# A change to a kernel

A Trainium2 kernel in raw Bass. Each change is traced through the code before it is run; then its result is given, and at the end why.

## The inputs

From the reference program:

~~~python
D_MODEL = 2048
BATCH = 1
SEQ = 256
DEPTH = 1
MIX_WIDTH = D_MODEL
DIFF_WIDTH = MIX_WIDTH // 2
MLA_WIDTH = MIX_WIDTH - DIFF_WIDTH
DH_DIFF = 64
DV_DIFF = 2 * DH_DIFF
H_DIFF = DIFF_WIDTH // DV_DIFF
QK_NOPE = 128
QK_ROPE = 64
QK_HEAD = QK_NOPE + QK_ROPE
V_MLA = 128
H_MLA = MLA_WIDTH // V_MLA
Q_LORA = 512
KV_LORA = 256
ROPE_THETA = 10000.0
D_FF = ((8 * D_MODEL + 3 * 256 - 1) // (3 * 256)) * 256
REL_BUCKETS = 32
REL_MAX_DIST = 128
Q_BLOCK = 128
EPS = 1e-6
Q_DIFF_COLS = H_DIFF * 2 * DH_DIFF
K_DIFF_COLS = H_DIFF * 2 * DH_DIFF
V_DIFF_COLS = H_DIFF * DV_DIFF
IN_COLS = Q_DIFF_COLS + K_DIFF_COLS + V_DIFF_COLS + Q_LORA + KV_LORA + QK_ROPE
MIX_WIDTH_2 = D_MODEL
GROUP_WIDTH = MIX_WIDTH_2 // 4
HEAD_DIM = 128
N_HEADS_PER_MIXER = GROUP_WIDTH // HEAD_DIM
CHUNK = 128
SHORT_CONV = 3
CONFORMER_CONV = 31
POOL_WINDOWS = (2, 4, 8, 16)
POOL_GROUP = GROUP_WIDTH // len(POOL_WINDOWS)
D_FF_2 = ((8 * D_MODEL // 3 + 255) // 256) * 256
PLE_DIM = 256
def setup_inputs(seed=0):
    out = dict(first_inputs(seed))
    for name, value in second_inputs(seed + 1).items():
        if name != "x":
            out[name + "_2"] = value
    return out
def setup_inputs(seed=0):
    import zlib
    import numpy as np
    out = dict(_drawn_inputs(seed))
    spreads = {}
    factors = {'g_norm1': 8.0,
     'g_q_diff': 8.0,
     'g_k_diff': 8.0,
     'lambda_vecs': 8.0,
     'g_subln': 24.021,
     'g_q_a': 8.0,
     'g_kv_a': 8.0,
     'g_q_mla': 8.0,
     'g_k_mla': 8.0,
     'g_norm2': 7.48,
     'sgu_ln_g_2': 49.6,
     'sgu_ln_b_2': 200.0,
     'sgu_b_2': 37.192,
     'cf_conv_b_2': 86.373,
     'cf_ln_g_2': 200.0,
     'cf_ln_b_2': 200.0,
     'norm_ple_g_2': 200.0,
     'norm_mix_g_2': 5.242,
     'pool_w_2': 3.689,
     'pool_scale_2': 8.0,
     'norm_ffn_g_2': 8.0,
     'p_2': 8.0,
     'w_ple_gate_2': 8.0,
     'w_ple_proj_2': 8.0}
    for name, (base, spread) in spreads.items():
        noise = np.random.default_rng([zlib.crc32(name.encode()), seed]).standard_normal(out[name].shape)
        drawn = base * np.exp(spread * noise) if base else spread * noise
        out[name] = __import__('jax').numpy.asarray(drawn.astype(out[name].dtype))
    for name, factor in factors.items():
        out[name] = (out[name] * factor).astype(out[name].dtype)
    return out
~~~

## The kernel

This version passes the check below. Parts that the changes do not touch are left out, as marked.

~~~python
import math
from contextlib import ExitStack
import concourse.bass as bass
import numpy as np
from concourse import mybir
F32 = mybir.dt.float32
F32R = mybir.dt.float32r
I32 = mybir.dt.int32
ALU = mybir.AluOpType
ACT = mybir.ActivationFunctionType
AX = mybir.AxisListType
P = 128
# ... lines 13 to 17 left out
PK = 2
UP = KT // PK
DFF = 5632
FFN_STEPS = DFF // NW
RAW, SPLIT = 6, 3
# ... lines 23 to 51 left out
    exact = half // 2
    n = np.abs(rel)
    large = exact + (np.log(np.maximum(n, 1).astype(np.float32) / np.float32(exact))
                     / np.float32(math.log(REL_MAX_DIST / exact)) * np.float32(half - exact)).astype(np.int32)
    bucket = np.where(rel > 0, half, 0) + np.where(n < exact, n, np.minimum(large, half - 1))
    bucket[2 * S - 1] = 0
    return bucket
def rope_tables():
    inv = (1.0 / (np.float32(10000.0) ** (np.arange(0, ROPE, 2, dtype=np.float32) / np.float32(ROPE)))).astype(np.float32)
    ang = np.arange(S, dtype=np.float32)[:, None] * inv[None, :]
    return np.concatenate([np.cos(ang), np.sin(ang)], axis=1).astype(np.float32)
def pool_matrices():
    s, t = np.arange(S)[:, None], np.arange(S)[None, :]
    out = []
    for w in POOL_WINDOWS:
        inside = ((s <= t) & (s > t - w)).astype(np.float64)
        out.append(inside / np.minimum(t + 1, w) - (s == t))
    return np.stack(out, axis=1).astype(np.float32)
def stages():
    sizes = (("in1", 8 * UP), ("q_b", 3 * 2), ("kv_b", 4), ("out1", 4 * UP),
             ("ffn1", FFN_STEPS * (2 * UP + 4 * 2)), ("in2", 8 * UP), ("out2", 4 * UP),
             ("ffn2", FFN_STEPS * (2 * UP + 4 * 2)), ("ple_g", 4 * UP))
    first, n = {}, 0
    for name, size in sizes:
        first[name] = n
        n += size
    return first, n
FIRST, PIECES = stages()
LO_DVE = FIRST["ffn1"] + AHEAD
LO_MIX, LO_POOL, LO_PLE = FIRST["in2"] + 6, FIRST["ffn2"] + UP, FIRST["ple_g"] + 6
LOW_RANGES = ((LO_DVE, True), (LO_MIX, False), (LO_POOL, True), (LO_PLE, False),
              (PIECES, True))
FFN_PIECES = FFN_STEPS * (2 * UP + 4 * 2)
FFN_HI = 6
CONVENTIONAL = [(part, j) for part in (0, 1) for j in range(2, UP)]
STEP_ORDER = [("c", 0), ("b11", 0), ("c", 1), ("sum_u", 0), ("sum_v", 0), ("b22", 0), ("c", 2), ("sum_w", 0), ("b21", 0), ("c", 3),
              ("sum_z", 0)] + [("c", k) for k in range(4, len(CONVENTIONAL))]
STEP_PIECES = [item for item in STEP_ORDER if item[0] not in ("sum_u", "sum_w", "sum_z")]
M_C0, M_B11, M_C1, M_V, M_B22, M_C2, M_B21, M_C3 = range(8)
LOW_FIRST = M_C3 + 1
GATE_END = 1 + STEP_PIECES.index(("c", UP - 3))
TURN_AFTER = ("c", 4)
SUMS = {"sum_u": 0, "sum_w": 1, "sum_z": 2}
def step_source(m):
    kind, k = STEP_PIECES[m]
    return {"c": CONVENTIONAL[k], "b11": (0, 2 * k), "sum_v": (1, 2 * k), "b22": (1, 2 * k + 1), "b21": (0, 2 * k + 1)}[kind]
def ffn_first(p):
    return next((FIRST[name] for name in ("ffn1", "ffn2") if FIRST[name] <= p < FIRST[name] + FFN_PIECES), None)
def hi_free(p):
# ... lines 101 to 115 stand in the diff
IN1_WOVEN = 3
IN1_BANKS = (0, 2, 4, 2, 0, 2, 0, 2)
LAT_TAIL = 832 - NW
def in1_piece(p):
    if p < UP * IN1_WOVEN:
        return p % IN1_WOVEN, p // IN1_WOVEN
    return p // UP, p % UP
def in1_end(r):
    return 1 + max(p for p in range(8 * UP) if in1_piece(p)[0] == r)
def in1_width(p):
    return LAT_TAIL if in1_piece(p)[0] == 1 else NW
IN2_ORDER = (5, 6, 7, 0, 1, 2, 4, 3)
N_SMALL = 3
N_OUT1, N_OUT2 = 23, 35
N_PLE = 19
MIX_ORDER = (3, 0, 1, 2)
LATE, LATE_TILES = 1, 4
MIX_TILES = [4 * g + k for g in MIX_ORDER for k in range(4)]
OUT2_PIECES = [(u, j) for first, end in ((0, 4), (4, 6), (6, 8)) for u in (0, 1) for j in range(first, end)] + \
    [(u, j) for u in (2, 3) for j in range(UP)]
OUT2_ENDS = (14, 16, 24, 32)
LEAD = 4
AUX = {"cols": (2, 9, 10, 11, 12, 13, 14, 15, 19, 20), "cq": 16, "ckv": 18, "mix1": 21, "gate": 29, "p": 33, "gate2": (34, 35, 40, 41), "h2": (36, 37, 38, 39, 42, 43, 44, 45), "in2": 46, "conf": 54, "pool": 57, "pool_w": 59, "su": 65, "ffn2": 71, "ple": 79}
OPERANDS = {"h1": 0, "cq": 8, "ckv": 10, "mix1": 11, "p": 19, "h2": 20, "in2": 28, "ffn2": 36, "ple": 44}
def aux_bank(b):
    if b in AUX["cols"][:EIGHTHS]:
        return 6
    return 4 + b % (3 if b < AUX["mix1"] else 4)
def aux_before(b):
    return next((k for k in range(b - 1, -1, -1) if aux_bank(k) == aux_bank(b)), None)
def build(nc, io):
    with ExitStack() as ctx:
        def sem(name):
            return ctx.enter_context(nc.semaphore(name))
        base = 16512
        def at(name, kb, shape, dt=F32):
            return nc.alloc_sbuf_tensor_at(name, shape, dt, offset=base + int(kb * 1024))
        x = at("x", 0, [P, TT, D])
        y = at("y", 16, [P, TT, D])
        raw = at("raw", 32, [P, RAW, PK, NW])
        w_lo = at("w_lo", 32, [P, RAW, PK, NW], F32R)
        w_hi = at("w_hi", 56, [P, SPLIT, PK, NW], F32R)
        fm_hi = at("fm_hi", 68, [P, KT, S], F32R)
        fm_lo = at("fm_lo", 84, [P, KT, S], F32R)
        fm_t = at("fm_t", 84, [P, KT, S])
        gate = at("gate", 100, [P, D])
        c_wide = at("c_wide", 100, [P, KT, 32])
        half_rows = at("half_rows", 102, [P, 2, NW])
        folded = at("folded", 189, [P, D])
# ... lines 165 to 259 left out
        def hi_tile(p):
            f = ffn_first(p)
            if f is None:
                return w_hi[:, p % SPLIT, :, :]
            k = (p - f) % FFN_HI
            return w_hi[:, (f + k) % SPLIT, :, :] if k < SPLIT else w_hi_more[k - SPLIT][:, :, :]
# ... lines 266 to 270 left out
        raw_landed = [sem(f"raw_landed{i}") for i in range(RAW)]
        hi_ready, lo_ready, pieces_used = sem("hi_ready"), sem("lo_ready"), sem("pieces_used")
        ada_landed = [sem(f"ada_landed{i}") for i in range(ADA)]
        ada_used, rows_ready, c_ready, ada_folded = sem("ada_used"), sem("rows_ready"), sem("c_ready"), sem("ada_folded")
        gated, h1_ready, lo_dve = sem("gated"), sem("h1_ready"), sem("lo_dve")
# ... lines 276 to 309 left out
        form_summed, form_hi, form_lo, form_used = sem("form_summed"), sem("form_hi"), sem("form_lo"), sem("form_used")
# ... lines 311 to 316 left out
        def sp_block2(sp, piece):
            def units(name, view, order):
                for n, u in enumerate(order):
                    for j in range(UP):
                        p = FIRST[name] + n * UP + j
                        if name == "in2" and (n, j) == (0, RAW):
# ... lines 323 to 328 left out
                        piece(p, p % RAW, view, j, u)
            units("in2", io["w_in_2"], IN2_ORDER)
            for n, (u, j) in enumerate(OUT2_PIECES):
                p = FIRST["out2"] + n
                piece(p, p % RAW, io["w_out_2"], MIX_TILES[j * PK] // PK, u)
# ... lines 334 to 338 left out
            sp.wait_ge(pieces_used, FIRST["ffn2"] + FFN_PIECES)
# ... lines 340 to 348 left out
        def sp_ffn(sp, piece, name, g_view, u_view, d_view, between=None):
            f = FIRST[name]
            for m in range(2 * UP):
                if m == RAW and between:
                    between()
                piece(f + m, (f + m) % RAW, (g_view, u_view)[m // UP], m % UP, 0)
            with sp.Fori(0, FFN_STEPS - 1) as i:
                for m in range(24):
                    p = i * 24 + f + 16 + m
                    slot = (f + 16 + m) % RAW
# ... lines 359 to 364 left out
            for d in range(8):
                p = f + 16 + 24 * (FFN_STEPS - 1) + d
                piece(p, p % RAW, d_view, (FFN_STEPS - 1) * 2 + d % 2, d // 2)
# ... lines 368 to 374 left out
        def _(sp):
            def piece(p, slot, view, j, u, width=NW):
                if not isinstance(p, int) or p >= RAW:
                    sp.wait_ge(pieces_used, p - RAW + 1)
                sp.dma_start(raw[:, slot, :, 0:width], weight_tile(view, u, j, width)).then_inc(raw_landed[slot], 16)
            def weights(p):
                if p < FIRST["q_b"]:
                    r, j = in1_piece(p)
                    u, width = IN1_ORDER[r], in1_width(p)
                    piece(p, p % RAW, io["w_in"], j, u, width)
                elif p < FIRST["kv_b"]:
                    u, j = (p - FIRST["q_b"]) // 2, (p - FIRST["q_b"]) % 2
                    piece(p, p % RAW, io["w_q_b"], j, u)
                elif p < FIRST["out1"]:
                    u = p - FIRST["kv_b"]
                    piece(p, p % RAW, io["w_kv_b"], 0, u)
                else:
                    u, j = (p - FIRST["out1"]) // UP, (p - FIRST["out1"]) % UP
                    piece(p, p % RAW, io["w_out"], j, u)
# ... lines 394 to 411 left out
            for p in range(FIRST["out1"] + RAW):
# ... lines 413 to 436 left out
            for m in range(RAW, 4 * UP):
# ... lines 438 to 449 left out
        def act_block2(env, operand_hi, squares_x, operand_while):
# ... lines 451 to 547 left out
            act_ffn(env, "ffn2", FFN_STEPS, operand_while)
# ... lines 549 to 570 left out
            def scaled(t, first, end):
                act.activation(result[:, t, first:end], result[:, t, first:end], ACT.Copy, scale=x_rstd[:, t:t + 1]).then_inc(last_act, 1)
# ... lines 573 to 580 left out
        def act_ffn(env, name, done, operand_while):
            act, split, splits, split_body = env
            f = FIRST[name]
            a, before = f + 2 * UP, FFN_STEPS - 1 if done else 0
# ... lines 585 to 598 left out
            def sum_hi(i, k, summed):
                act.wait_ge(form_summed, i * 4 + 4 * before + summed)
                act.activation(sum_w_hi[k][:, :, :], sum_raw[k][:, :, :], ACT.Copy).then_inc(form_hi, 1)
            def forms(i):
                split_body(i, a, 24, (M_C0, M_B11))
                sum_hi(i, 0, 1)
                split_body(i, a, 24, (M_C1,))
                act.wait_ge(form_summed, i * 4 + 4 * before + 2)
                split_body(i, a, 24, (M_V, M_B22, M_C2))
                act.wait_ge(pieces_used, i * 24 + a + M_B11 + 1)
# ... lines 609 to 611 left out
                split_body(i, a, 24, (M_B21, M_C3))
# ... lines 613 to 622 left out
            with act.Fori(0, FFN_STEPS - 2) as i:
                split_body(i, a, 24, range(LOW_FIRST, 14))
# ... lines 625 to 629 left out
            i = FFN_STEPS - 2
            split_body(i, a, 24, range(LOW_FIRST, 14))
# ... lines 632 to 637 left out
            p = a + 24 * (FFN_STEPS - 1)
# ... lines 639 to 644 left out
        def _(act):
            def split(p, like, rounds, width=NW):
                slot = like % RAW
# ... lines 648 to 650 left out
                act.activation(hi_tile(like)[:, :, 0:width], raw[:, slot, :, 0:width], ACT.Copy).then_inc(hi_ready, 1)
            def splits(a, b, width=NW):
                for p in range(a, min(b, PIECES)):
                    split(p, p, 16 * (p // RAW + 1), width)
            def split_body(i, a, body, which):
                for m in which:
                    p = a + m
                    split(i * body + p, p, i * (16 * (body // RAW)) + 16 * (p // RAW + 1))
            def operand_hi(dst, gain, banks, first_bank, start=0, shift=None):
                for k in range(start, banks):
# ... lines 661 to 663 left out
                    for kt in (2 * k, 2 * k + 1):
                        src, scale = bank[:, kt % 2 * S:(kt % 2 + 1) * S], gain[:, kt:kt + 1]
                        if shift is None:
# ... lines 667 to 670 left out
            def squares_x(before, u):
                act.wait_ge(x_cols, before + u + 1)
# ... lines 673 to 676 left out
            def operand_while(p, unit_pieces, before, bank, gain, late=True, ahead=0):
                if not ahead:
                    splits(p + AHEAD, p + 2 * unit_pieces + AHEAD)
                for u in range(4):
                    squares_x(before, u)
# ... lines 682 to 709 left out
            def part_splits(a, b):
                for p in range(a, b):
                    split(p, p, 16 * (p // RAW + 1), in1_width(p) if p < FIRST["q_b"] else NW)
# ... lines 713 to 833 left out
                        if p < f - 3:
                            embedding_hi(p - 98 - AHEAD)
                    embedding_hi(2)
                    embedding_hi(3)
                cols = slice(u * NW, (u + 1) * NW)
                for t in range(TT):
                    if u == 3 and t == 1:
                        splits(f, f + 1)
                    act.wait_ge(x_ready, u + 1 + (t if u == 3 else 0))
                    last = act.activation(y[:, t, cols], x[:, t, cols], ACT.Square, accum_out=x_sq[:, 4 * t + u:4 * t + u + 1])
                last.then_inc(sumsq_act, 1)
                if u == 1:
                    operand_hi(p_hi, unit_gain, 1, AUX["p"])
            def embedding_unit(u):
                act.wait_ge(emb_summed, u + 1)
                act.wait_ge(unit_read, N_PLE + u)
                for t in range(TT):
                    last = act.activation(emb_first[:, t, u * NW:(u + 1) * NW], ps[:, 2 * ((N_PLE + u) % 2) + t, :], ACT.Copy, scale=0.5)
                last.then_inc(unit_read, 1)
            act.wait_ge(rstd_ready, 2)
            scale_second(0)
            scale_second(1)
            embedding_unit(0)
            embedding_unit(1)
            operand_hi(fm_hi, gain2, 2, AUX["h2"], shift=shift2)
            embedding_unit(2)
            splits(f + 1, f + 2)
            operand_hi(fm_hi, gain2, 4, AUX["h2"], 2, shift2)
            embedding_unit(3)
            splits(f + 2, f + 3)
            scale_second(2)
            scale_second(3)
            splits(f + AHEAD, f + AHEAD + 1)
            operand_hi(fm_hi, gain2, 6, AUX["h2"], 4, shift2)
            splits(f + AHEAD + 1, f + AHEAD + 2)
            operand_hi(fm_hi, gain2, 8, AUX["h2"], 6, shift2)
            splits(f + AHEAD + 2, f + 2 * AHEAD)
            act_ffn(act_ffn_env, "ffn1", 0, operand_while)
            act_block2(act_ffn_env, operand_hi, squares_x, operand_while)
        def pool_block2(pool, rests, rest_loop):
            rests(FIRST["in2"] + AHEAD, LO_MIX)
            pool.wait_ge(block2_landed, 5 * 16)
            pool.affine_select(out=sgu_rows[:, :, :], in_=sgu_rows[:, :, :], compare_op=ALU.is_ge, fill=0.0, base=0,
                               pattern=[[0, 4], [-1, P]], channel_multiplier=1).then_inc(sgu_masked, 1)
            pool.wait_ge(part_hi, 5)
            pool.wait_ge(part_lo, 2)
            pool.tensor_tensor(mix_lo[:, 4:8, :], part[:, 0, :, :], mix_hi[:, 4:8, :], ALU.subtract).then_inc(part_lo, 1)
            pool_ffn(rests, rest_loop, pool, "ffn2", LO_POOL - FIRST["ffn2"], True)
            rests(FIRST["ple_g"] + AHEAD, LO_PLE)
# ... lines 883 to 895 stand in the diff
        def _(pool):
            def mla_operands():
                half, steps = ROPE // 2, [0]
                def stepped(ins):
                    steps[0] += 1
                    ins.then_inc(mla_step, 1)
                    pool.wait_ge(mla_step, steps[0])
                def rope_gains(g):
                    cos, sin = cs[:, :, 0:half], cs[:, :, half:ROPE]
                    g1 = g[:, 0:half].unsqueeze(1).to_broadcast([P, TT, half])
                    g2 = g[:, half:ROPE].unsqueeze(1).to_broadcast([P, TT, half])
                    for k, (a, b) in enumerate(((cos, g1), (sin, g2), (cos, g2), (sin, g1))):
                        last = pool.tensor_tensor(turn[:, k, :, 0:half], a, b, ALU.mult)
                    stepped(last)
                def spread(width, t):
                    return rstd[:, 16 + 8 * t:24 + 8 * t].unsqueeze(2).to_broadcast([P, HEADS, width])
                pool.wait_ge(mla_rstd, 1)
                rope_gains(gk_rope)
                rt = rope_t[:, :, 0:TT * half].rearrange("p a (t c) -> p a t c", t=TT)
                k1, k2 = lat[:, :, 768:768 + half], lat[:, :, 768 + half:832]
                for o, (a, b, op) in enumerate((((k1, 0), (k2, 1), ALU.subtract), ((k2, 2), (k1, 3), ALU.add))):
                    pool.tensor_tensor(rt[:, 0], a[0], turn[:, a[1], :, 0:half], ALU.mult)
                    stepped(pool.tensor_tensor(rt[:, 1], b[0], turn[:, b[1], :, 0:half], ALU.mult))
                    stepped(pool.tensor_tensor(rope_k[:, :, o * half:(o + 1) * half], rt[:, 0], rt[:, 1], op))
                rope_gains(gq_rope)
                for t in range(TT):
                    pool.tensor_tensor(k_pe[:, t, :, :], rope_k[:, t, :].unsqueeze(1).to_broadcast([P, HEADS, ROPE]),
                                       spread(ROPE, t), ALU.mult)
                    pool.tensor_tensor(kv_mla[:, t, :, 0:NOPE], kv_mla[:, t, :, 0:NOPE], spread(NOPE, t), ALU.mult)
                rt = rope_t[:, :, :].rearrange("p a (h c) -> p a h c", h=HEADS)
                for t in range(TT):
                    x1, x2 = q_mla[:, t, :, NOPE:NOPE + half], q_mla[:, t, :, NOPE + half:QK]
                    for o, (a, b, op) in enumerate((((x1, 0), (x2, 1), ALU.subtract), ((x2, 2), (x1, 3), ALU.add))):
                        pool.tensor_tensor(rt[:, 0], a[0], turn[:, a[1], t, 0:half].unsqueeze(1).to_broadcast([P, HEADS, half]), ALU.mult)
                        stepped(pool.tensor_tensor(rt[:, 1], b[0], turn[:, b[1], t, 0:half].unsqueeze(1).to_broadcast([P, HEADS, half]),
                                                   ALU.mult))
                        stepped(pool.tensor_tensor(q_pe[:, t, :, o * half:(o + 1) * half], rt[:, 0], rt[:, 1], op))
                pool.sem_inc(mla_ready, 1)
            def rest(p, like, width=NW):
                slot = like % RAW
                pool.wait_ge(hi_ready, p + 1)
                pool.tensor_tensor(w_lo[:, slot, :, 0:width], raw[:, slot, :, 0:width], hi_tile(like)[:, :, 0:width],
                                   ALU.subtract).then_inc(lo_ready, 1)
            def rests(a, b, width=NW):
                for p in range(a, min(b, PIECES)):
                    rest(p, p, width)
            def rest_loop(i, a, body, which):
                for m in which:
                    rest(i * body + a + m, a + m)
# ... lines 945 to 961 left out
            pool_ffn(rests, rest_loop, pool, "ffn1", LO_DVE - FIRST["ffn1"], False)
            pool_block2(pool, rests, rest_loop)
        def dve_block2(env):
# ... lines 965 to 996 left out
            for k in range(2):
                bank = aux()
                dve.wait_ge(part_hi, k + 1)
                for e in range(2):
                    g = 2 * k + e
                    last = dve.scalar_tensor_tensor(mix_lo[:, 12 + g, :], bank[:, e * S:(e + 1) * S], col_b[:, 48 + g:49 + g],
                                                    mix_hi[:, 12 + g, :], ALU.mult, ALU.subtract)
# ... lines 1004 to 1028 left out
            for t in range(TT):
                for h in range(4):
                    k = 4 * t + h
                    v = z[:, t, 512 + h * P:512 + (h + 1) * P]
                    last = dve.tensor_scalar(v, v, mean_var[:, k, 0:1], rstd[:, k:k + 1], ALU.subtract, ALU.mult)
# ... lines 1034 to 1076 left out
            for k in range(2):
                bank = aux()
                dve.wait_ge(part_hi, 2 + k + 1)
                link(dve.scalar_tensor_tensor(mix_lo[:, 2 * k:2 * k + 2, :].rearrange("p k t -> p (k t)"), bank, 0.5,
                                              mix_hi[:, 2 * k:2 * k + 2, :].rearrange("p k t -> p (k t)"), ALU.mult, ALU.subtract))
# ... lines 1082 to 1118 left out
            dve.scalar_tensor_tensor(mix_lo[:, 8:12, :].rearrange("p k t -> p (k t)"), conf, 0.5,
                                     mix_hi[:, 8:12, :].rearrange("p k t -> p (k t)"), ALU.mult, ALU.subtract).then_inc(part_lo, 1)
# ... lines 1121 to 1138 left out
            dve_ffn(env, "ffn2", FFN_STEPS, col_b[:, 16:32])
# ... lines 1140 to 1175 left out
        def dve_ffn(env, name, done, next_gain):
            dve, link = env["dve"], env["link"]
            f = FIRST[name]
            a, before = f + 2 * UP, FFN_STEPS - 1 if done else 0
            def mix_operands():
                full = sum_raw[0][:, :, :].rearrange("p k n -> p (k n)").rearrange("p (k t) -> p k t", t=S)
                first, second = slice(0, P), slice(P, S)
                link(dve.tensor_tensor(full, fm_hi[:, 0:4, :], fm_lo[:, 0:4, :], ALU.add))
                link(dve.tensor_tensor(mixed_tiles[:, 1, :, :], full[:, 0:2, second], full[:, 2:4, second], ALU.subtract))
                link(dve.tensor_tensor(mixed_tiles[:, 2, :, :], mixed_tiles[:, 1, :, :], full[:, 0:2, first], ALU.subtract))
                dve.tensor_tensor(mixed_tiles[:, 3, :, :], full[:, 0:2, first], full[:, 0:2, second], ALU.subtract)
                link(dve.tensor_tensor(mixed_tiles[:, 0, :, :], mixed_tiles[:, 2, :, :], full[:, 2:4, first], ALU.add))
                dve.sem_inc(mixed_raw, 1)
                dve.wait_ge(mixed_hi_ready, 2 if done else 1)
                dve.tensor_tensor(mixed_lo[:, :, :, :], mixed_tiles[:, :, :, :], mixed_hi[:, :, :, :], ALU.subtract).then_inc(mixed_lo_ready, 1)
            def hidden_of(j, up):
                dve.wait_ge(silu_step, j + 1)
                if done:
                    for t in range(TT):
                        last = dve.scalar_tensor_tensor(hidden[:, t, :], silu_t[:, t, :], x_gate[:, t:t + 1], up[:, t, :], ALU.mult, ALU.mult)
                else:
                    last = dve.scalar_tensor_tensor(hidden[:, :, :], silu_t[:, :, :], 0.5, up, ALU.mult, ALU.mult)
                last.then_inc(hidden_ready, 1)
            def silu_first():
                dve.wait_ge(tanh_done, done + 1)
                dve.scalar_tensor_tensor(silu_t[:, :, :], silu_t[:, :, :], 1.0, ps[:, 0:2, :], ALU.add, ALU.mult).then_inc(silu_step, 1)
                dve.wait_ge(silu_step, done + 1)
                dve.sem_inc(gate_read, 1)
                dve.wait_ge(pieces_used, a)
                if done:
                    dve.wait_ge(hidden_turned, done)
                hidden_of(done, ps[:, 2:4, :])
            def gate_sums(i):
                dve.wait_ge(pieces_used, i * 24 + a + GATE_END)
                for t in range(TT):
                    last = dve.tensor_tensor(sums[:, t, :], ps[:, t, :], sums[:, t, :], ALU.add)
                last.then_inc(gate_read, 1)
                dve.wait_ge(gate_read, i + done + 2)
            def silu(i):
                dve.wait_ge(tanh_done, i + done + 2)
                dve.scalar_tensor_tensor(silu_t[:, :, :], silu_t[:, :, :], 1.0, sums[:, 0:2, :], ALU.add, ALU.mult).then_inc(silu_step, 1)
            def up_sums(i):
                dve.wait_ge(pieces_used, i * 24 + a + 2 * UP)
                for t in range(TT):
                    last = dve.tensor_tensor(sums[:, 2 + t, :], ps[:, 2 + t, :], sums[:, 2 + t, :], ALU.add)
                last.then_inc(up_read, 1)
                dve.wait_ge(up_read, i + before + 1)
                dve.wait_ge(hidden_turned, i + done + 1)
                hidden_of(i + done + 1, sums[:, 2:4, :])
            def drain_forms(i):
                dve.wait_ge(form_used, i * 3 + 3 * before + 3)
                dve.wait_ge(sum_copied, i + before + 1)
                dve.tensor_tensor(sums[:, 1, :], ps[:, 7, :], sums[:, 0, :], ALU.add).then_inc(drain_step, 1)
                dve.wait_ge(drain_step, i * 2 + 2 * before + 1)
                dve.tensor_tensor(sums[:, 2, :], ps[:, 5, :], sums[:, 1, :], ALU.subtract).then_inc(drain_step, 1)
                dve.wait_ge(drain_step, i * 2 + 2 * before + 2)
                dve.tensor_tensor(sums[:, 1, :], sums[:, 1, :], ps[:, 6, :], ALU.add)
                dve.tensor_tensor(sums[:, 3, :], sums[:, 2, :], ps[:, 6, :], ALU.subtract).then_inc(drained, 1)
                dve.wait_ge(drained, i + before + 1)
            def hidden_lo(n, hi=hid_hi, lo=hid_lo, bank=4):
                dve.wait_ge(hid_hi_ready, n)
                dve.tensor_tensor(lo[:, :, :].rearrange("p k t -> p (k t)"), ps[:, bank:bank + 2, :].rearrange("p b t -> p (b t)"),
                                  hi[:, :, :].rearrange("p k t -> p (k t)"), ALU.subtract).then_inc(hid_lo_ready, 1)
# ... lines 1239 to 1248 stand in the diff
            def piece_raw(m):
                return raw[:, (a + m) % RAW, :, :]
            def summed(i, n):
                dve.wait_ge(form_summed, i * 4 + 4 * before + n)
            def forms(i, adds=None):
                if adds:
                    adds(2)
                dve.wait_ge(form_used, i * 3 + 3 * before + 1)
# ... lines 1257 to 1281 stand in the diff
                m = i * 4 + 4 * done + d
                dve.wait_ge(pieces_used, i * 24 + a + 18 + 2 * d)
                dve.wait_ge(down_read, LEAD + m - 3)
                cols, to = slice(d * NW, (d + 1) * NW), x if done else ungated
                for t in range(TT):
                    last = dve.tensor_tensor(to[:, t, cols], ps[:, 4 + 2 * (d % 2) + t, :], to[:, t, cols], ALU.add)
                last.then_inc(down_read, 1)
            def settle(d):
                cols = slice(d * NW, (d + 1) * NW)
                dve.wait_ge(down_read, LEAD + (FFN_STEPS - 2) * 4 + d + 1)
                link(dve.tensor_tensor(ungated[:, :, cols], ungated[:, :, cols], gate2[:, cols].unsqueeze(1).to_broadcast([P, TT, NW]), ALU.mult))
                link(dve.tensor_tensor(x[:, :, cols], x[:, :, cols], ungated[:, :, cols], ALU.add))
            def add_last(d, end):
                m = 4 * (done + FFN_STEPS - 1) + d
                dve.wait_ge(pieces_used, end)
                cols, b = slice(d * NW, (d + 1) * NW), 2 * ((d + 1) % 2)
                if not done:
                    for t in range(TT):
                        last = dve.tensor_tensor(ps[:, b + t, :], ps[:, b + t, :], gate2[:, cols], ALU.mult)
                    last.then_inc(gated, 1)
                    dve.wait_ge(gated, d + 1)
                dve.wait_ge(down_read, LEAD + m - 3)
                for t in range(TT):
                    last = dve.tensor_tensor(x[:, t, cols], ps[:, b + t, :], x[:, t, cols], ALU.add)
                last.then_inc(down_read, 1)
                dve.wait_ge(down_read, LEAD + m + 1)
                dve.sem_inc(x_cols, 1)
            def step_body(i):
                drain_forms(i)
                hidden_lo(i + done + 1)
                gate_sums(i)
                silu(i)
                up_sums(i)
                add_step(i, 0)
                add_step(i, 1)
            mix_operands()
            if not done:
                dve.wait_ge(emb_spilled, 16)
                link(dve.memset(ungated[:, :, :], 0.0))
            silu_first()
            forms(0)
            with dve.Fori(0, FFN_STEPS - 2) as i:
                step_body(i)
                forms(i + 1, lambda d: add_step(i, d))
            i = FFN_STEPS - 2
            step_body(i)
            hidden_lo(i + done + 2, last_hi, last_lo, 0)
            if not done:
                settle(0)
            add_step(i, 2)
# ... lines 1332 to 1337 left out
            p = a + 24 * (FFN_STEPS - 1)
# ... lines 1339 to 1344 left out
        def _(dve):
            counts = {"step": 0, "aux": 0, "stage": OPERANDS["cq"], "low": LO_MIX}
# ... lines 1347 to 1383 left out
            def operand_lo(hi, lo, gain, banks, start=0):
                for k in range(start, banks):
# ... lines 1386 to 1388 left out
                    for kt in (2 * k, 2 * k + 1):
                        last = dve.scalar_tensor_tensor(lo[:, kt, :], bank[:, kt % 2 * S:(kt % 2 + 1) * S], gain[:, kt:kt + 1],
                                                        hi[:, kt, :], ALU.mult, ALU.subtract)
# ... lines 1392 to 1394 left out
            def h2_lo(k):
# ... lines 1396 to 1405 left out
                dve.tensor_tensor(fm_lo[:, 2 * k:2 * k + 2, :].rearrange("p k t -> p (k t)"), stage[:, k % 4, :],
                                  fm_hi[:, 2 * k:2 * k + 2, :].rearrange("p k t -> p (k t)"), ALU.subtract).then_inc(stage_lo, 1)
            def rest(p):
                slot, width = p % RAW, in1_width(p) if p < FIRST["q_b"] else NW
                dve.wait_ge(hi_ready, p + 1)
                dve.tensor_tensor(w_lo[:, slot, :, 0:width], raw[:, slot, :, 0:width], hi_tile(p)[:, :, 0:width],
                                  ALU.subtract).then_inc(lo_dve, 1)
# ... lines 1413 to 1421 left out
            def lows(end):
                for p in range(counts["low"], end):
                    rest(p)
                counts["low"] = max(counts["low"], end)
                if end == LO_POOL:
                    counts["low"] = LO_PLE
# ... lines 1428 to 1440 left out
            def h1_lo(k):
                dve.wait_ge(stage_hi, k + 1)
                dve.tensor_tensor(fm_lo[:, 2 * k:2 * k + 2, :], fm_t[:, 2 * k:2 * k + 2, :], fm_hi[:, 2 * k:2 * k + 2, :],
                                  ALU.subtract).then_inc(stage_lo, 1)
# ... lines 1445 to 1447 left out
            def copy_unit(r, end, dst, width=NW, scale=None, bank=None):
                dve.wait_ge(pieces_used, end)
                for t in range(TT):
                    src = ps[:, (2 * (r % 2) if bank is None else bank) + t, 0:width]
                    if scale is None:
# ... lines 1453 to 1494 left out
            link(dve.tensor_tensor(lam[:, 0:1], lam[:, 1:2], lam[:, 0:1], ALU.subtract))
# ... lines 1496 to 1660 left out
            def embedding_lo(u):
                dve.wait_ge(emb_hi_ready, u + 1)
                dve.tensor_tensor(emb_w_lo[u][:, :, :], emb_raw[u][:, :, :], emb_w_hi[u][:, :, :], ALU.subtract).then_inc(emb_lo_ready, 1)
# ... lines 1664 to 1724 left out
        def pe_block2(env, counts):
            pe, fill, turn_tiles, turn_y, product, unit, unit_by_tiles = (env[k] for k in ("pe", "fill", "turn_tiles", "turn_y", "product", "unit", "unit_by_tiles"))
            f = FIRST["in2"]
            def z_unit(n, part=None):
                if n == 0:
                    pe.wait_ge(down_read, LEAD + 4 * FFN_STEPS - 1)
# ... lines 1731 to 1792 left out
            def out_part(u, first, part):
                unit(N_OUT2 - 4 + u, mix_hi, mix_lo, KT, o + first - part.start // PK, mixers=True, part=part)
# ... lines 1795 to 1814 left out
            pe_ffn(env, "ffn2", FFN_STEPS, N_OUT2, AUX["ple"], OPERANDS["ffn2"])
            g, after = FIRST["ple_g"], OPERANDS["ple"]
            pe.wait_ge(down_read, LEAD + 2 * 4 * FFN_STEPS - 1)
# ... lines 1818 to 1823 left out
        def pe_ffn(env, name, done, units, aux_before, operand_after):
            pe, product = env["pe"], env["product"]
            f = FIRST[name]
            a, before = f + 2 * UP, FFN_STEPS - 1 if done else 0
# ... lines 1828 to 1834 left out
                    env["turn_y"](2, 4, 8)
                product(fm_hi, fm_lo, KT, f, banks, NW, f, operand_after, part=range(early.stop, KT))
            def turn_hidden(n, bank=4):
                pe.wait_ge(hidden_ready, n)
                for k in range(4):
                    for t in range(TT):
                        last = pe.transpose(ps[:, bank + k // 2, k % 2 * S + t * P:k % 2 * S + (t + 1) * P],
                                            hidden[:, t, k * P:(k + 1) * P], ident[:, :])
                last.then_inc(hidden_turned, 1)
            def low_wait(i, m):
                by_dve, count = low_count(a + m)
                pe.wait_ge(lo_dve if by_dve else lo_ready, i * LOWS_A_STEP[by_dve] + count)
            def three_passes(bank, h, l, wh, wl, start, stop):
                for k, (left, right) in enumerate(((h, wh), (l, wh), (h, wl))):
                    last = pe.matmul(bank, left, right, start=start and k == 0, stop=stop and k == 2)
                return last
            def piece_tiles(m, kt):
                return hi_tile(a + m)[:, kt, :], w_lo[:, (a + m) % RAW, kt, :]
            def conventional(i, m, k):
                part, j = CONVENTIONAL[k]
                low_wait(i, m)
                for e in range(PK):
                    kt = PK * j + e
                    wh, wl = piece_tiles(m, e)
                    for t in range(TT):
                        first = (k == 0 or part == 1 and t == 1 and CONVENTIONAL[k - 1][0] == 0) and e == 0
                        final = j == UP - 1 and e == PK - 1
                        last = three_passes(ps[:, 2 * part + t, :], fm_hi[:, kt, t * P:(t + 1) * P], fm_lo[:, kt, t * P:(t + 1) * P],
                                            wh, wl, first, final)
                last.then_inc(pieces_used, 1)
            def form(bank, operands, weights, start, stop):
                for e in range(PK):
                    h, l = operands(e)
                    wh, wl = weights(e)
                    last = three_passes(ps[:, bank, :], h, l, wh, wl, start and e == 0, stop and e == PK - 1)
                return last
            def plain(kt, t):
                return lambda e: (fm_hi[:, kt + e, t * P:(t + 1) * P], fm_lo[:, kt + e, t * P:(t + 1) * P])
            def mixture(k):
                return lambda e: (mixed_hi[:, k, e, :], mixed_lo[:, k, e, :])
            def sum_tiles(k):
                return lambda e: (sum_w_hi[k][:, e, :], sum_w_lo[k][:, e, :])
            def sum_wait(i, k):
                pe.wait_ge(form_lo, i * 3 + 3 * before + k + 1)
            def gate_up(i):
                pe.wait_ge(gate_read, i + done + 1)
                for kind, k in STEP_ORDER:
                    m = STEP_PIECES.index((kind, k)) if (kind, k) in STEP_PIECES else None
                    if kind == "c":
                        conventional(i, m, k)
                    elif kind == "b11":
                        pe.wait_ge(down_read, LEAD + i * 4 + 4 * done - 1)
                        low_wait(i, m)
                        form(4, plain(0, 0), lambda e: piece_tiles(m, e), True, True).then_inc(pieces_used, 1)
                    elif kind == "sum_u":
                        sum_wait(i, 0)
                        form(5, mixture(1), sum_tiles(0), True, True).then_inc(form_used, 1)
                    elif kind == "sum_v":
                        pe.wait_ge(down_read, LEAD + i * 4 + 4 * done)
                        low_wait(i, m)
                        form(6, mixture(3), lambda e: piece_tiles(m, e), True, True).then_inc(pieces_used, 1)
                    elif kind == "b22":
                        pe.wait_ge(hidden_ready, i + done + 1)
                        low_wait(i, m)
                        form(2, mixture(0), lambda e: piece_tiles(m, e), True, False).then_inc(pieces_used, 1)
                    elif kind == "sum_w":
                        sum_wait(i, 1)
                        form(7, mixture(2), sum_tiles(1), True, True).then_inc(form_used, 1)
                    elif kind == "b21":
                        low_wait(i, m)
                        form(0, plain(2, 0), lambda e: piece_tiles(m, e), False, False).then_inc(pieces_used, 1)
                    else:
                        sum_wait(i, 2)
                        form(1, plain(2, 1), sum_tiles(2), False, False).then_inc(form_used, 1)
                    if (kind, k) == TURN_AFTER:
                        pe.wait_ge(drained, i + before + 1)
                        turn_hidden(i + done + 1)
                pe.wait_ge(hid_lo_ready, i + done + 1)
            def down(i, ds=range(4)):
                for d in ds:
                    pe.wait_ge(down_read, LEAD + i * 4 + 4 * done + d - 1)
                    b = 4 + 2 * (d % 2)
                    for kt in range(4):
                        m = 16 + 2 * d + kt // PK
                        if kt % PK == 0:
                            low_wait(i, m)
                        wh, wl = piece_tiles(m, kt % PK)
                        for t in range(TT):
                            last = three_passes(ps[:, b + t, :], hid_hi[:, kt, t * P:(t + 1) * P], hid_lo[:, kt, t * P:(t + 1) * P],
                                                wh, wl, kt == 0, kt == 3)
                        if kt % PK == PK - 1:
                            last.then_inc(pieces_used, 1)
            gate_first()
            product(fm_hi, fm_lo, KT, f + UP, (ps[:, 2, :], ps[:, 3, :]), NW)
            pe.wait_ge(aux_drained, aux_before)
            pe.wait_ge(mixed_lo_ready, 2 if done else 1)
            with pe.Fori(0, FFN_STEPS - 2) as i:
                gate_up(i)
                down(i)
            i = FFN_STEPS - 2
            gate_up(i)
            down(i, range(0, 2))
            turn_hidden(i + done + 2, 0)
            down(i, range(2, 4))
            m, p = 4 * (done + FFN_STEPS - 1), a + 24 * (FFN_STEPS - 1)
            pe.wait_ge(hid_lo_ready, done + FFN_STEPS)
            for d in range(4):
                if d >= 2:
                    pe.wait_ge(down_read, LEAD + m + d - 1)
                    env["turn_x"](8 if done else 0, d - 2)
                b = 2 * ((d + 1) % 2)
                product(last_hi, last_lo, 4, p + 2 * d, (ps[:, b, :], ps[:, b + 1, :]), NW, p + 2 * d)
            env["turn_x"](8 if done else 0, 2)
        @block.tensor
        def _(pe):
            counts = {"aux": 0}
            def fill():
                b = counts["aux"]
                counts["aux"] += 1
                before = aux_before(b)
                if before is not None:
                    pe.wait_ge(aux_drained, before + 1)
# ... lines 1957 to 1971 left out
            def product(hi, lo, kts, p, banks, width=NW, like=None, operand_after=None, mixers=False, part=None, tiles=range(TT)):
                like = p if like is None else like
                for kt in part or range(kts):
# ... lines 1975 to 1978 left out
                    if kt % PK == 0:
                        if operand_after is not None:
                            pe.wait_ge(stage_lo, operand_after + kt // 2 + 1)
                        by_dve, count = low_count(piece)
                        pe.wait_ge(lo_dve if by_dve else lo_ready, p + (kt // PK + count - piece))
                    wh, wl = hi_tile(piece)[:, kt % PK, 0:width], w_lo[:, piece % RAW, kt % PK, 0:width]
# ... lines 1985 to 1991 left out
            def unit(r, hi, lo, kts, p, width=NW, operand_after=None, mixers=False, part=None):
                if r >= 2 and (part is None or part.start == 0):
# ... lines 1994 to 2043 left out
            def turn_x(before, u):
                pe.wait_ge(x_cols, before + u + 1)
# ... lines 2046 to 2235 left out
def by_ada_pieces(w):
    out = []
    for first, end, part in ADA_GROUPS:
        v = w.reshape(KT, P, 6, D)[:, :, first:end]
# ... lines 2240 to 2242 left out
        elif part is None:
# ... lines 2244 to 2292 left out
~~~

## The check

Each version is built for the chip and then run in the instruction-level simulator with its race detector on. The run must end, and the outputs must be finite and agree with the reference within bounds. A version can fail by a data race, a semaphore race, a deadlock, NaN or inf, wrong values, a read of memory that it has not written, or a refusal by the build. The simulator fills memory that was never written with NaN and refuses most reads of bytes that still belong to an earlier tile.

## Change 1, to the kernel above

~~~diff
--- before.py
+++ after.py
@@ -101,15 +101,12 @@
     f = ffn_first(p)
     return p + 1 - (FFN_HI if f is not None and p - f >= FFN_HI else SPLIT)
 def low_by_dve(p):
-    f = ffn_first(p)
-    if f is not None and f + 2 * UP <= p < f + FFN_PIECES - UP:
-        return M_B11 <= (p - f - 2 * UP) % 24 <= M_C3
     return next(by_dve for end, by_dve in LOW_RANGES if p < end)
 LOW_COUNTS, low_totals = [], {True: 0, False: 0}
 for low_piece in range(PIECES):
     low_totals[low_by_dve(low_piece)] += 1
     LOW_COUNTS.append((low_by_dve(low_piece), low_totals[low_by_dve(low_piece)]))
-LOWS_A_STEP = {True: M_C3, False: 24 - M_C3}
+LOWS_A_STEP = {True: 0, False: 24}
 def low_count(p):
     return LOW_COUNTS[p]
 IN1_ORDER = (6, 7, 0, 1, 2, 3, 4, 5)
@@ -883,13 +880,12 @@
         def pool_ffn(rests, rest_loop, pool, name, first, done):
             f = FIRST[name]
             a, before = f + 2 * UP, FFN_STEPS - 1 if done else 0
-            rests(f + first, a + M_B11)
-            with pool.Fori(0, FFN_STEPS - 2) as i:
-                pool.wait_ge(form_lo, i * 3 + 3 * (before + 1))
-                rest_loop(i, a, 24, range(LOW_FIRST, 24 + M_B11))
-            i = FFN_STEPS - 2
-            pool.wait_ge(form_lo, i * 3 + 3 * (before + 1))
-            rest_loop(i, a, 24, range(LOW_FIRST, 24))
+            rests(f + first, a)
+            with pool.Fori(0, FFN_STEPS - 1) as i:
+                for m, sums_needed in ((M_C0, 0), (M_B11, 1), (M_V, 2), (M_B22, 3), (M_B21, 4)):
+                    if sums_needed:
+                        pool.wait_ge(form_summed, i * 4 + 4 * before + sums_needed)
+                    rest_loop(i, a, 24, {M_C0: (M_C0,), M_B11: (M_B11, M_C1), M_V: (M_V,), M_B22: (M_B22, M_C2), M_B21: range(M_B21, 24)}[m])
             p = a + 24 * (FFN_STEPS - 1)
             rests(p, p + UP + AHEAD)
         @block.gpsimd
@@ -1239,10 +1235,6 @@
             def landed(i, m):
                 p = a + m
                 dve.wait_ge(raw_landed[p % RAW], i * (16 * (24 // RAW)) + 16 * (p // RAW + 1))
-            def low(i, m):
-                p = a + m
-                dve.wait_ge(hi_ready, i * 24 + p + 1)
-                dve.tensor_tensor(w_lo[:, p % RAW, :, :], raw[:, p % RAW, :, :], hi_tile(p), ALU.subtract).then_inc(lo_dve, 1)
             def sum_low(i, k):
                 dve.wait_ge(form_hi, i * 3 + 3 * before + k + 1)
                 dve.tensor_tensor(sum_w_lo[k][:, :, :], sum_raw[k][:, :, :], sum_w_hi[k][:, :, :], ALU.subtract).then_inc(form_lo, 1)
@@ -1257,25 +1249,17 @@
                 landed(i, M_B11)
                 landed(i, M_V)
                 dve.tensor_tensor(sum_raw[0][:, :, :], piece_raw(M_B11), piece_raw(M_V), ALU.add).then_inc(form_summed, 1)
-                low(i, M_B11)
                 if adds:
                     adds(3)
-                low(i, M_C1)
                 landed(i, M_B22)
                 dve.tensor_tensor(piece_raw(M_V), piece_raw(M_V), piece_raw(M_B22), ALU.add).then_inc(form_summed, 1)
                 summed(i, 1)
                 dve.tensor_tensor(sum_raw[1][:, :, :], sum_raw[0][:, :, :], piece_raw(M_B22), ALU.add).then_inc(form_summed, 1)
                 sum_low(i, 0)
-                summed(i, 2)
-                low(i, M_V)
-                low(i, M_B22)
-                low(i, M_C2)
                 landed(i, M_B21)
                 summed(i, 3)
                 dve.tensor_tensor(sum_raw[2][:, :, :], sum_raw[1][:, :, :], piece_raw(M_B21), ALU.add).then_inc(form_summed, 1)
                 sum_low(i, 1)
-                low(i, M_B21)
-                low(i, M_C3)
                 summed(i, 4)
                 sum_low(i, 2)
             def add_step(i, d):
~~~

### Trace

1. The hunks in order.
- `low_by_dve` loses its FFN branch, and `LOWS_A_STEP` becomes `{True: 0, False: 24}`. This touches the thresholds on `lo_dve` and `lo_ready`.
- `pool_ffn` now runs 10 trips that cover all 24 lows of a step. New waits on `form_summed` appear and the waits on `form_lo` go. It touches the `w_lo` slots.
- In `dve_ffn` the helper `low` goes.
- In `forms` seven `low` calls and one `summed(i, 2)` go.

2. Counting of lows. `FFN_STEPS` = 5632/512 = 11 (taking `NW` = 512), `UP` = 8, and `FFN_PIECES` = 264. With the branch gone, `LOW_RANGES` decides: pieces below `LO_DVE` are DVE's, then Pool's up to `LO_MIX`, DVE's up to `LO_POOL`, Pool's up to `LO_PLE`, and DVE's to the end.
- Pool in ffn1 does `rests(f + first, a)`, from f+AHEAD to f+15. Ten trips of 24 follow, f+16 to f+255. Then `rests(p, p + UP + AHEAD)` runs from f+256 to FIRST["in2"]+AHEAD-1, and `pool_block2` continues to `LO_MIX`.
- The ffn2 call starts at `LO_POOL - FIRST["ffn2"]` = 8, so f+8 to f+15, then the same ten trips, ending where `rests(FIRST["ple_g"] + AHEAD, LO_PLE)` continues.
- Every piece has exactly one producer, in piece order.

3. Does one trip do all 24 once? The tuple gives 0; then 1, 2; then 3; then 4, 5; then `range(6, 24)`. That is 24 in ascending order. PE's `low_wait` takes `lo_ready` at `i * 24 + count`: on trip 0 with m=1 it needs the count of piece a+1, on trip 5 it needs 120 more, and on trip 9 it needs 216 more. Pool adds exactly 24 a trip, so the thresholds agree. `product` uses `p + (kt // PK + count - piece)` from the same table, so later stages shift with it.

4. Overwriting raw too early. `raw` and `w_lo` share offset 32, so a low destroys its raw piece. Who still reads it?
- B11 is read by the first sum, which increments `form_summed` to 4i+1; Pool's B11 waits for that.
- V is read by the first sum and rewritten in place by `piece_raw(M_V) + piece_raw(M_B22)`, which gives 4i+2; Pool's V waits for 2.
- B22 is read by that sum and by `sum_raw[1]`, which gives 4i+3; Pool's B22 waits for 3.
- B21 is read by `sum_raw[2]`, which gives 4i+4; Pool's B21 waits for 4.
- C0, C1, C2 and C3 are in no sum.
The only incrementer printed is DVE, one FIFO queue by the Trainium skill (PSUM page, engine vs sequencer instructions), so a count of n means the nth sum.

5. The other readers of those slots. ACT reads raw to form hi, and `rest` waits `hi_ready` ≥ p+1. ACT waits `form_summed` 2 before splitting V, so hi and low are both made from the summed V. The next DMA into a slot waits `pieces_used` ≥ p-5, which PE raises only after `lo_ready`. DVE's earlier reads are thus ordered before the DMA through Pool and PE.

6. Does the lost `form_lo` wait leave pieces 8 to 23 unguarded? Piece 9 shares slot (a+3)%6 with V. Its DMA waits until V is used, V's use waits for V's low, and that low waits for `form_summed` 2. Piece 10 follows B22 likewise with 3, and piece 12 follows B21 with 4. Pool writes only `w_lo` in these calls and reads hi tiles, which ACT filled before `hi_ready`. The printed `hi_free` formula holds FFN tiles until the piece six earlier is used; the line applying it is left out.

7. Can the new waits form a cycle? For trip i+1:
- `adds(2)` waits for `pieces_used` through piece 21 of step i. Pool has already finished step i through 23, and none of those lows after B21 needs DVE.
- B11 and V land when pieces 19 and 21 of step i have been used. The first sum runs and Pool does B11 and C1.
- `adds(3)` needs piece 23, whose low is done.
- B22 lands after piece 22, so sums 2 and 3 run and Pool can do V and B22 after ACT's splits.
- B21 lands after C0 of the new step is used. C0's low comes before any `form_summed` wait, and PE's C0 needs only `gate_read` from the preceding `step_body`. Sum 4 runs and Pool takes 6 to 23.
PE's b11 needs the add of d=2 and its sum_v the add of d=3, both issued earlier in `forms`. ACT's wait for `pieces_used` B11 is met because Pool's B11 needs only sum 1 and an earlier hi.

8. First trip and last. `forms(0)` comes after `silu_first`, which waits `pieces_used` ≥ a; Pool's lows through a-1 do not wait on sums. DVE waits `form_used` ≥ 1 there while PE's printed increments come only later. That looks circular, yet `drain_forms` needs only sum_u and sum_w at its threshold of 3, which fits a head start of one; the line giving it is left out, and the change touches neither side. `forms` runs for i = 0 and for i+1 = 1..9, ten times, matching ten Pool trips. In ffn2, `before` = 10, so the first wait is 41, after the 40 increments of ffn1.

9. DVE neighbours after the removals. Removing instructions can expose a same-engine read after write; the Trainium skill (VectorE page) says the drain does not make that safe.
- `sum_raw[1]` reads `sum_raw[0]` behind `summed(i, 1)`; `sum_raw[2]` reads `sum_raw[1]` behind `summed(i, 3)`.
- Each `sum_low` waits for `form_hi`, raised by ACT from the same sum, and the last also waits for `summed(i, 4)`.
- No later DVE line in `forms` reads the new V, so the lost `summed(i, 2)` guarded only the removed low.
- `add_step` carries its own `down_read` wait.

10. PE lost its waits on `lo_dve` in the loop. Did they also order PSUM reuse? Bank 4 and bank 6 have `down_read`, bank 2 has `hidden_ready`, and banks 0 and 1 have `gate_read`. PE's sum operands have `form_lo`, still incremented three times a step. Those are explicit.

11. Legality: Pool's subtract takes three SBUF operands, as elsewhere in `rest`; PSUM is not involved. `hi_tile(a + m)` with m up to 23 falls inside the FFN range, and 24 is a multiple of both 6s, so slot and tile repeat each trip.

12. Weighing: the riskiest new access is Pool's in-place low of B22 over raw that DVE still sums. `pool.wait_ge(form_summed, ... + 3)` closes it, after the last read. Counts, order and progress agree on every printed line; the residue is in lines left out, such as a hard-coded `lo_dve` count. The forecast is a pass.

Verdict before the run: it passes the check (chance of passing: 88 in 100).

### Result

The version passed the check. It also gave the right result on a Trainium2 chip.

## Why change 1 passed

A near version read memory that it had not written, or went out of bounds:

~~~text
RuntimeError: Attempt to read data for sbuf tensor raw_51 (id: 8) accessed memory that's potentially conflicting with
  - w_lo_52 (line 149, 
~~~

From that version to this one:

~~~diff
--- before.py
+++ after.py
@@ -883,5 +883,8 @@
             rests(f + first, a)
             with pool.Fori(0, FFN_STEPS - 1) as i:
-                rest_loop(i, a, 24, range(24))
+                for m, sums_needed in ((M_C0, 0), (M_B11, 1), (M_V, 2), (M_B22, 3), (M_B21, 4)):
+                    if sums_needed:
+                        pool.wait_ge(form_summed, i * 4 + 4 * before + sums_needed)
+                    rest_loop(i, a, 24, {M_C0: (M_C0,), M_B11: (M_B11, M_C1), M_V: (M_V,), M_B22: (M_B22, M_C2), M_B21: range(M_B21, 24)}[m])
             p = a + 24 * (FFN_STEPS - 1)
             rests(p, p + UP + AHEAD)
@@ -1866,5 +1869,4 @@
                     elif kind == "b11":
                         pe.wait_ge(down_read, LEAD + i * 4 + 4 * done - 1)
-                        pe.wait_ge(form_summed, i * 4 + 4 * before + 1)
                         low_wait(i, m)
                         form(4, plain(0, 0), lambda e: piece_tiles(m, e), True, True).then_inc(pieces_used, 1)
@@ -1878,5 +1880,4 @@
                     elif kind == "b22":
                         pe.wait_ge(hidden_ready, i + done + 1)
-                        pe.wait_ge(form_summed, i * 4 + 4 * before + 3)
                         low_wait(i, m)
                         form(2, mixture(0), lambda e: piece_tiles(m, e), True, False).then_inc(pieces_used, 1)
@@ -1885,5 +1886,4 @@
                         form(7, mixture(2), sum_tiles(1), True, True).then_inc(form_used, 1)
                     elif kind == "b21":
-                        pe.wait_ge(form_summed, i * 4 + 4 * before + 4)
                         low_wait(i, m)
                         form(0, plain(2, 0), lambda e: piece_tiles(m, e), False, False).then_inc(pieces_used, 1)
~~~

The change moves the seven low parts that DVE made in each FFN step to Pool, which now makes all 24. `w_lo` and `raw` share offset 32, so Pool's subtract in `rest` destroys the raw piece in that slot. DVE still reads B11, V, B22 and B21 from raw through `piece_raw` to form the sums. While DVE made those lows itself, its own queue put each `low` behind the sums that read the piece, with `summed(i, 2)` ahead of V's low. On another engine that order is gone.

`pool.wait_ge(form_summed, i * 4 + 4 * before + sums_needed)` restores it: 1 before B11, 2 before V, 3 before B22, 4 before B21, each after the last sum that reads the piece.

The near version ran `rest_loop(i, a, 24, range(24))` with no such wait on Pool. Its `form_summed` waits stood on PE before b11, b22 and b21, which delays the use of `w_lo`, not its writing. The message fits: a read of `raw_51` met bytes now belonging to `w_lo_52`. The message names neither instruction nor piece, but the printed readers of raw in these FFN steps are ACT's splits, Pool's own `rest` and the DVE sums; Pool's wait on `hi_ready` puts ACT's read of a piece first, and for V also the sums, since ACT waits `form_summed` 2 before that split, so the last DVE sums that read B11, B22 and B21 are the readers left unordered. The rule comes from the code's shared offset and the message.

The trace in hindsight. The forecast was right. Step 4 decided it, pairing each overwritten piece with the sum that last reads it; the near run shows that hazard is real. Step 7 overstates one point: when DVE reaches `adds(2)`, `add_step(i, 1)` has only shown pieces through 19 used, so "already finished step i through 23" is not established; the argument needs only that Pool waits on no sum after B21. Step 8's head start of one was inferred, not read: `forms(0)` waits for one `form_used` increment before PE's first, and `drain_forms` waits for three on trip 0, of which sum_u and sum_w give two. Both thresholds fit it. Steps 6 and 8 rested on left-out lines, the `hi_free` wait and the `form_used` start; the pass settles both for the simulator. Step 5's claim that ACT waits 2 before V is in the printed `forms`. The reported chip run also gave the right result.

To carry over. When work that overwrites a shared buffer in place moves from one engine to another, list the old engine's remaining reads of those bytes and check that the new writer is ordered behind the last of them, by its own wait or through other engines' waits that lead to it; a wait on the consumer does not guard the write.
